# A change to a kernel

A Trainium2 kernel in raw Bass. Each change is traced through the code before it is run; then its result is given, and at the end why.

## The inputs

From the reference program:

~~~python
D_MODEL = 1024
BATCH = 1
SEQ = 512
DEPTH = 1
N_META = 16
D_MIX = 2 * D_MODEL
D_SSD = D_MIX // 2
SSD_HEAD_DIM = 64
SSD_HEADS = D_SSD // SSD_HEAD_DIM
SSD_GROUPS = 2
SSD_HEADS_PER_GROUP = SSD_HEADS // SSD_GROUPS
SSD_STATE = 128
SSD_CONV = 4
SSD_CHUNK = 256
D_XBC = D_SSD + 2 * SSD_GROUPS * SSD_STATE
D_S5 = D_MIX - D_SSD
S5_GROUP_WIDTH = 16
S5_GROUPS = D_S5 // S5_GROUP_WIDTH
S5_STATE = 64
D_FF = 4 * D_MODEL
D_IN_PROJ = D_SSD + D_XBC + SSD_HEADS + D_S5
NORM_EPS = 1e-5
DT_MIN = 0.001
DT_MAX = 0.1
_first_inputs = first_inputs
_narrow_inputs = first_inputs
DEPTH_2 = 2
CTX_LEN = 256
GRID_W = 64
CONV_DIM = 512
CONV_K = 31
NA_HEADS = 8
HEAD_DIM = 64
NA_DIM = NA_HEADS * HEAD_DIM
NA_KH_MAX = 8
NA_KW = 16
ROPE_THETA = 10000.0
FFN_DIM = 2816
FFN_CONV_K = 3
N_BRANCH = 2
EPS = 1e-6
GLU_END = 2 * CONV_DIM
QKV_END = GLU_END + 3 * NA_DIM
IN_DIM = QKV_END + N_BRANCH * D_MODEL
_drawn_inputs = setup_inputs
def setup_inputs(seed=0):
    out = dict(first_inputs(seed))
    for name, value in second_inputs(seed + 1).items():
        if name != "x":
            out[name + "_2"] = value
    return out
def setup_inputs(seed=0):
    import zlib
    import numpy as np
    out = dict(_drawn_inputs(seed))
    spreads = {}
    factors = {'lam_re': 6.675,
     'ctx_2': 2.748,
     'norm1_g_2': 8.0,
     'conv_dw_b_2': 8.0,
     'conv_ln_g_2': 8.0,
     'conv_ln_b_2': 8.0,
     'na_rpb_2': 8.0,
     'norm2_g_2': 6.392,
     'ffn_dw_b_2': 6.896,
     'final_norm_g_2': 2.837}
    for name, (base, spread) in spreads.items():
        noise = np.random.default_rng([zlib.crc32(name.encode()), seed]).standard_normal(out[name].shape)
        drawn = base * np.exp(spread * noise) if base else spread * noise
        out[name] = jnp.asarray(drawn.astype(out[name].dtype))
    for name, factor in factors.items():
        out[name] = (out[name] * factor).astype(out[name].dtype)
    return out
~~~

## The kernel

This version passes the check below. Parts that the changes do not touch are left out, as marked.

~~~python
import math
import numpy as np
import concourse.bass as bass
import concourse.mybir as mybir
from concourse.alu_op_type import AluOpType as ALU
F32 = mybir.dt.float32
F32R = mybir.dt.float32r
ACT = mybir.ActivationFunctionType
AX = mybir.AxisListType
P = 128
DM = 1024
NT = DM // P
SEQ, N_META = 512, 16
# ... lines 14 to 27 left out
CONV, KTAP = 512, 31
PADT = KTAP // 2
# ... lines 30 to 36 left out
R = 4
CREDIT = 4
U_U, U_DT, U_XBC, U_Z = 0, 8, 9, 21
U_OUT1, U_GLU, U_OUT2, U_FF = 29, 37, 53, 61
N_B1 = U_FF + 4 * 16
N_ADA = 2 * 48
U_ADA = U_GLU + R
N_LAYER = 20 + 24 + 8 + 16 + 8 + 16 + 8 + 12 + 8
N_UNITS = N_B1 + 3 * N_LAYER + 8
# ... lines 46 to 48 left out
def vec_layout():
    at = 0
    for name, n in ([("g_mix", 8), ("cw0", 12), ("cw1", 12), ("cw2", 12), ("cw3", 12), ("cb", 12),
                     ("dtb", 1), ("alog", 1), ("dskip", 8), ("g_ssd", 8), ("b_glu", 16), ("g_s5", 8),
                     ("g_mlp", 8), ("g_final", 8), ("gf2", 8), ("c", 16), ("eps5", 1), ("eps6", 1), ("halfpi", 1), ("one", 1)]
                    + [(f"{n}{l}", k) for l in range(2) for n, k in
                       (("bada", 48), ("n1", 8), ("n2", 8), ("dw", 4 * KTAP), ("dwb", 4), ("lng", 4), ("lnb", 4),
# ... lines 56 to 62 left out
class Steps:
    def __init__(self, sem, names, first=0):
        self.sem, self.names, self.n = sem, names, len(names)
        self.first, self.taken = first, 0
    def part(self, passes):
        s = Steps(self.sem, self.names, self.taken)
        self.taken += passes
        return s
    def credit(self, eng):
        eng.nop().then_inc(self.sem, CREDIT * self.n)
    def past(self, step, i=0, back=0):
        return (i + (self.first + CREDIT - back)) * self.n + self.names.index(step) + 1
def build(nc, A, out):
    base, K = 16640, 1024
    def at(name, shape, offset, dt=F32):
        assert base + offset + int(np.prod(shape[1:])) * 4 <= 229368, name
        return nc.alloc_sbuf_tensor_at(name, shape, dt, offset=base + offset, align_bytes=4)
# ... lines 80 to 87 left out
    whi = at("whi", [P, R, 8, P], 16 * K, F32R)
    wlo = at("wlo", [P, R, 8, P], 32 * K, F32R)
    O_H, O_HC, O_X = 48 * K, 64 * K, 72 * K
    res = at("res", [P, NT, SEQ], O_H)
    resc = at("resc", [P, NT, CTX], O_HC)
    XB = NT * TM * 4
    xhi = at("xhi", [P, NT, TM], O_X, F32R)
    xlo = at("xlo", [P, NT, TM], O_X + XB, F32R)
    O_HH = O_X + 2 * XB
    O_HL = O_HH + 16 * K
    hhi = at("hhi", [P, NT, SEQ], O_HH, F32R)
    hlo = at("hlo", [P, NT, SEQ], O_HL, F32R)
    O_C = O_HL + 16 * K
# ... lines 101 to 107 left out
    O_KC = O_M + 832 + 256
    kctx = at("kctx", [P, 4, CTX], O_KC)
    vctx = at("vctx", [P, 2, CONV], O_KC + 4 * K)
    SC = O_KC + 8 * K
    ps = nc.alloc_psum_tensor("ps", [P, 8, 512], F32)
# ... lines 113 to 120 left out
    def col(name, k=0):
        return vec[:, bass.ds(VEC[name][0] + k, 1)]
    def colr(name, n, k=0):
        return vec[:, VEC[name][0] + k:VEC[name][0] + k + n]
# ... lines 125 to 128 left out
    acc_free = [sem(f"acc_free{s}") for s in range(R)]
# ... lines 130 to 136 left out
    def loop(eng, n, body):
        if n == 1:
            body(0)
        else:
            with eng.Fori(0, n) as i:
                body(i)
# ... lines 143 to 146 left out
    def split_hi(act, g, i=0, rb=0):
        if g >= N_UNITS:
# ... lines 149 to 153 left out
    def split_lo(pool, g, i=0, rb=0):
        if g >= N_UNITS:
# ... lines 156 to 159 left out
    def pool_units(pool, U, n, per=4):
        def body(i):
            for j in range(per):
                split_lo(pool, U + j + R, i, per // R)
        loop(pool, n, body)
    def act_units(act, U, n, per=4):
# ... lines 166 to 168 left out
        loop(act, min(n, (N_UNITS - R - U) // per), body)
    def pe_unit(pe, g, i, rb, xh, xl, T, nk=8, ready=None, dual=False, wide=False, c0=0):
        s, rnd = slot(g, i, rb)
        pe.wait_ge(lo_done[s], raw_round(g if g < U_GLU else g + R, i, rb) + (1 if g < U_GLU else 0))
        pe.wait_ge(acc_free[s], rnd + 1)
        parts = [(s, 0, T)] if not wide else [(2 * s, 0, T)] if T <= 512 else [(2 * s, 0, HALF), (2 * s + 1, HALF, TM)]
        last = None
        for kt in range(nk):
            if ready is not None:
# ... lines 178 to 188 left out
    def read_out(g, i=0, rb=0, back=0):
        return slot(g, i, rb)[1] + 2 - back
    def all_freed(eng, U):
        for s in range(R):
            eng.wait_ge(acc_free[s], (U - 1 - s) // R + 2 if U > s else 1)
    NS = SC + 32 * K
# ... lines 195 to 202 left out
    def norm_act(act, n, src, T, eps, ready=None, split=True, shift=None, dst=None):
        for kt in range(NT):
            if ready is not None:
# ... lines 206 to 211 left out
        act.activation(flat(o, T), ps[:, 6:8, 0:HALF] if T > 512 else ps[:, 7, 0:T], ACT.Sqrt,
                                  bias=col(eps)).then_inc(n_root.sem, 1)
        if split:
            for kt in range(NT):
                act.wait_ge(n_t.sem, n_t.past("t", hi_before[n] + kt))
                b = shift(kt) if shift else 0.0
                act.activation((dst or (xhi, xlo))[0][:, kt, 0:T], ntt[:, kt % 2, 0:T], ACT.Identity, bias=b).then_inc(n_hi.sem, 1)
# ... lines 219 to 226 left out
    def norm_dve(dve, n, src, T, gain, split=True, shift=None, dst=None):
# ... lines 228 to 237 left out
        dve.reciprocal(r, r)
# ... lines 239 to 268 left out
    xin = at("xin", [P, NT, TM], O_HH)
    cin = at("cin", [P, 2, 3 + TM + 1], O_HH)
    cac = at("cac", [P, 2, TM], O_HH + 8 * (TM + 4))
    zs = at("zs", [P, NT, SEQ], O_HL)
    uT = at("uT", [P, NT, TM], SC)
    xbc = at("xbc", [P, XBC_TILES, NCH * CHUNK], SC + 4 * NT * TM)
# ... lines 275 to 281 left out
    s_conv = steps("conv", "conv")
# ... lines 283 to 295 left out
    def proj_act(act):
        def u_body(i):
            for j in range(4):
                s, rnd = slot(U_U + j, i, 1)
                act.wait_ge(unit_done[s], rnd + 2)
                act.activation(flat(uT[:, i * 4 + j], TM), acc(s, TM), ACT.Copy).then_inc(acc_free[s], 1)
# ... lines 302 to 305 left out
        act.activation(flat(dtx[:, :], TM), ps[0:16, 2 * s:2 * s + 2, 0:HALF], ACT.Identity, bias=col("dtb")[0:16]).then_inc(acc_free[s], 1)
        act.activation(sp1[:, 0:1], col("alog")[0:16], ACT.Exp).then_inc(s_dta.sem, 1)
        split_hi(act, U_DT + R)
        act.wait_ge(s_dtd.sem, s_dtd.past("absneg"))
        act.activation(dty[:, :], dty[:, :], ACT.Exp)
        act.drain()
        act.activation(dty[:, :], dty[:, :], ACT.Ln, bias=1.0).then_inc(s_dta.sem, 1)
        act.wait_ge(s_cz, 1)
        def x_body(i):
            for j in range(4):
# ... lines 316 to 318 left out
                act.wait_ge(s_conv.sem, s_conv.past("conv", m, 2))
                act.activation(flat(cin[:, j % 2, 3:3 + TM], TM), acc(s, TM), ACT.Copy).then_inc(acc_free[s], 1)
                split_hi(act, U_XBC + j + R, i, 1)
                act.wait_ge(s_conv.sem, s_conv.past("conv", m))
                act.activation(xbc[:, m, FRONT:], cac[:, j % 2], ACT.Silu).then_inc(s_xbc.sem, 1)
        loop(act, 3, x_body)
        def z_body(i):
            for j in range(4):
                s, rnd = slot(U_Z + j, i, 1)
                act.wait_ge(unit_done[s], rnd + 2)
                act.activation(zs[:, i * 4 + j], acc(s, SEQ), ACT.Silu).then_inc(acc_free[s], 1)
                split_hi(act, U_Z + j + R, i, 1)
        loop(act, 2, z_body)
    def proj_dve(dve):
# ... lines 333 to 335 left out
        dve.wait_ge(acc_free[U_DT % R], U_DT // R + 2)
# ... lines 337 to 347 left out
        def body(i):
            for j in range(4):
                m = i * 4 + j
                dve.wait_ge(acc_free[(U_XBC + j) % R], read_out(U_XBC + j, i, 1))
                dve.wait_ge(s_xbc.sem, s_xbc.past("x", m, 2))
                o = cac[:, j % 2]
                dve.tensor_scalar(o, cin[:, j % 2, 0:TM], col("cw0", m), col("cb", m), ALU.mult, ALU.add)
                for k in range(1, 4):
                    dve.drain()
                    ins = dve.scalar_tensor_tensor(o, cin[:, j % 2, k:k + TM], col(f"cw{k}", m), o, ALU.mult, ALU.add)
# ... lines 358 to 369 left out
    def ada_dve(dve):
        for l in range(2):
            b = colr(f"bada{l}", 48).unsqueeze(2).to_broadcast([P, 48, 2])
            dve.tensor_tensor(mod[:, l], mod[:, l], b, ALU.add)
        dve.drain()
        for l in range(2):
            for k, off in ((0, 8), (1, 32)):
                g = colr(f"n{k + 1}{l}", 8).unsqueeze(2).to_broadcast([P, 8, 2])
# ... lines 378 to 390 left out
    ce = at("ce", [P, 16, CHUNK], O_H + 8 * K)
    eb = at("eb", [P, 16, CHUNK], O_HH)
# ... lines 393 to 397 left out
    def ssd_pe(pe):
        all_freed(pe, U_OUT1)
        def body(c):
# ... lines 401 to 412 left out
            for h in range(16):
                last = pe.matmul(bc[:, h], ident[0:16, h:h + 1].to_broadcast([16, P]), ads[:, 0], start=True, stop=True)
# ... lines 415 to 427 left out
    def ssd_act(act):
        def body(c):
            act.wait_ge(d_p.sem, d_p.past("bc", c))
            act.wait_ge(d_v.sem, d_v.past("state", c, 1))
            act.activation(eb[:, :], bc, ACT.Exp).then_inc(d_a.sem, 1)
            act.wait_ge(d_v.sem, d_v.past("dl", c))
            act.activation(wd[:, :], wd[:, :], ACT.Exp).then_inc(d_a.sem, 1)
            act.activation(dte[:, :], dte[:, :], ACT.Exp).then_inc(d_a.sem, 1)
        loop(act, NCH, body)
    def ssd_pool(pool):
        def body(c):
# ... lines 439 to 441 left out
            for g in range(2):
                h = slice(8 * g, 8 * g + 8)
                ins = pool.tensor_tensor(ce[:, h], eb[:, h], xc[:, 10 + g].unsqueeze(1).to_broadcast([P, 8, CHUNK]), ALU.mult)
            ins.then_inc(d_g.sem, 1)
        loop(pool, NCH, body)
    def ssd_dve(dve):
# ... lines 448 to 451 left out
        def body(c):
            t = bass.ds(c * CHUNK, CHUNK)
# ... lines 454 to 462 left out
            dve.tensor_tensor(cbm[:, :], ps[:, 3, 0:256].rearrange("p (a b) -> p a b", a=2),
                                      tri.unsqueeze(1).to_broadcast([P, 2, CHUNK]), ALU.mult).then_inc(d_v.sem, 1)
            dve.drain()
            dve.tensor_tensor(xdt[:, :], ps[:, 0:2].rearrange("p a (h d) -> p (a h) d", d=HEAD),
                                      adt[:, 1].unsqueeze(2).to_broadcast([P, 16, HEAD]), ALU.mult).then_inc(d_v.sem, 1)
# ... lines 468 to 473 left out
            dve.tensor_tensor(xe[:, :], xdt[:, :], dte[:, :].unsqueeze(2).to_broadcast([P, 16, HEAD]), ALU.mult).then_inc(d_v.sem, 1)
            for g in range(2):
                h = slice(8 * g, 8 * g + 8)
                ins = dve.tensor_tensor(wd[:, h], wd[:, h], cbm[:, g].unsqueeze(1).to_broadcast([P, 8, CHUNK]), ALU.mult)
            ins.then_inc(d_v.sem, 1)
            dve.wait_ge(d_p.sem, d_p.past("y", c))
            for m in range(8):
                ins = dve.scalar_tensor_tensor(Y[:, m, t], xc[:, m], col("dskip", m),
# ... lines 482 to 484 left out
            dve.tensor_tensor(st[:, :], st[:, :], eb[:, :, CHUNK - 1:].to_broadcast([P, 16, HEAD]), ALU.mult)
# ... lines 486 to 495 left out
    def add_pe(pe, U, n, xh, xl, T, nk=8, ready=None):
        if ready is not None:
# ... lines 498 to 500 left out
    def add_dve(dve, U, n, dst, T, gate=None):
        def body(i):
            for j in range(4):
# ... lines 504 to 507 left out
                if gate is None:
# ... lines 509 to 511 left out
                ins.then_inc(acc_free[s], 1)
        loop(dve, n, body)
        dve.drain()
    Z1, Z2, ZB = O_HC, SC + 4 * NT * TM, O_KC
# ... lines 516 to 560 left out
    def s5_param_act(act):
        act.wait_ge(s_5in, 48)
        act.wait_ge(s_yg.sem, s_yg.past("gated"))
        act.activation(q(LS), q(LS), ACT.Exp).then_inc(e_pa.sem, 1)
        act.wait_ge(e_pv.sem, e_pv.past("ls"))
        act.activation(q(MG), q(X1), ACT.Exp)
        act.activation(q(M8), q(X1), ACT.Exp, scale=8.0).then_inc(e_pa.sem, 1)
        act.wait_ge(e_pv.sem, e_pv.past("angle"))
        act.activation(q(SN), q(RR), ACT.Sin)
        act.activation(q(CN), q(Q1), ACT.Sin, bias=col("halfpi"), scale=-1.0).then_inc(e_pa.sem, 1)
    def s5_param_dve(dve):
# ... lines 572 to 602 left out
        dve.reciprocal(q(DEN), q(DEN))
# ... lines 604 to 614 left out
        wide = lambda x: x.unsqueeze(2).to_broadcast([P, NPAIR, 16])
        cmul(dve, bbar[:, 0], bbar[:, 1], (bc5[:, 0], bc5[:, 1]), (wide(q(CR)), wide(q(CI))), ta, tb)
        for a, n in ((1, 1), (2, 2), (4, 4)):
            ta, tb = (t[:, 0:n * NPAIR].rearrange("p (a b) -> p a b", a=n) for t in (t1, t2))
            b = tuple(pw[:, r, a].unsqueeze(1).to_broadcast([P, n, NPAIR]) for r in range(2))
# ... lines 620 to 627 left out
        while n < NB:
            m = min(n, NB - n)
            for c0 in range(0, m, 16):
                w = min(16, m - c0)
                ta, tb = (t[:, 0:NPAIR * w].rearrange("p (a b) -> p a b", a=NPAIR) for t in (t1, t2))
                b = tuple(q(E8 + r).unsqueeze(2).to_broadcast([P, NPAIR, w]) for r in range(2))
# ... lines 634 to 639 left out
    def s5_dve(dve):
        def body(i):
            pr = bass.ds(i * 4, 4)
# ... lines 643 to 646 left out
            pk = tuple(pw[:, r, 0:8, pr].rearrange("p k q -> p q k").unsqueeze(3).to_broadcast([P, 4, 8, 16]) for r in range(2))
            bb = tuple(bbar[:, r, pr].unsqueeze(2).to_broadcast([P, 4, 8, 16]) for r in range(2))
            cmul(dve, ba[:, 0], ba[:, 1], bb, pk, ta, tb)
            ta, tb = (t[:, 0:576].rearrange("p (q k h) -> p q k h", q=4, k=9) for t in (t1, t2))
            pk = tuple(pw[:, r, 0:9, pr].rearrange("p k q -> p q k").unsqueeze(3).to_broadcast([P, 4, 9, 16]) for r in range(2))
            cc = tuple(bc5[:, 2 + r, pr].unsqueeze(2).to_broadcast([P, 4, 9, 16]) for r in range(2))
# ... lines 653 to 671 left out
            dve.tensor_tensor(dd[:, :], ident[0:16, 0:16].unsqueeze(1).to_broadcast([16, 8, 16]),
                              d5[:, bass.ds(i * 8, 8)].unsqueeze(2).to_broadcast([16, 8, 16]), ALU.mult)
# ... lines 674 to 677 left out
            dve.tensor_copy(dec[:, :, 1:], pm[:, M8, pr].unsqueeze(2).to_broadcast([P, 4, NB - 1]))
# ... lines 679 to 711 left out
            dve.tensor_copy(mod[:, :].rearrange("p l m c -> p (l m c)")[:, bass.ds(i * 24, 24)], ps[:, 3, 0:24]).then_inc(s_ac, 1)
            dve.drain()
        loop(dve, NT, body)
    def s5_pe(pe):
        pe.wait_ge(s_m0, 1)
        all_freed(pe, U_GLU)
# ... lines 718 to 796 left out
    sgl = at("sgl", [P, 2, SEQ], SC + 16 * K)
    s5o = at("s5o", [P, NT, SEQ], SC)
    def pairs_pe(pe, U, n, xh, xl, T):
        loop(pe, n, lambda i: [pe_unit(pe, U + j, i, 1, xh, xl, T) for j in range(4)])
    def glu_act(act):
        act.wait_ge(f_v.sem, f_v.past("lo", NT - 1))
        def body(i):
            for j in range(2):
                split_hi(act, U_GLU + 2 * j + R, i, 1)
                s, rnd = slot(U_GLU + 2 * j + 1, i, 1)
                act.wait_ge(unit_done[s], rnd + 2)
                act.wait_ge(acc_free[(U_GLU + 2 * j) % R], read_out(U_GLU + 2 * j, i, 1, 1))
                act.activation(sgl[:, j], ps[:, s, :], ACT.Sigmoid, bias=col("b_glu", i * 2 + j + 8)).then_inc(acc_free[s], 1)
                split_hi(act, U_GLU + 2 * j + 1 + R, i, 1)
        loop(act, 4, body)
    def glu_dve(dve):
        def body(i):
            for j in range(2):
                s, rnd = slot(U_GLU + 2 * j, i, 1)
                dve.wait_ge(unit_done[s], rnd + 2)
                dve.wait_ge(acc_free[(U_GLU + 2 * j + 1) % R], read_out(U_GLU + 2 * j + 1, i, 1))
                ins = dve.scalar_tensor_tensor(s5o[:, i * 2 + j], ps[:, s, :], col("b_glu", i * 2 + j), sgl[:, j], ALU.add, ALU.mult)
                ins.then_inc(acc_free[s], 1)
            dve.drain()
        loop(dve, 4, body)
    rl = at("rl", [P, 2, SEQ], SC)
    m_v, m_h, m_l = steps("mlp_square", "v"), steps("mlp_hi", "hi"), steps("mlp_lo", "lo")
    rv = at("rv", [P, 2, SEQ], SC + 4 * K)
# ... lines 825 to 836 left out
    def mlp_act(act):
        act.wait_ge(n_hi.sem, n_hi.past("hi", hi_before[NORM["mlp"]] + NT - 1))
        def chunk(c):
            for m in range(8):
# ... lines 841 to 844 left out
                ins.then_inc(acc_free[s], 1)
                split_hi(act, U_FF + m + R, c, 4)
                act.wait_ge(m_v.sem, m_v.past("v", c * 8 + m))
                act.activation(hhi[:, m], rv[:, m % 2], ACT.Copy).then_inc(m_h.sem, 1)
            for m in range(8):
                split_hi(act, U_FF + 8 + m + R, c, 4)
        loop(act, 4, chunk)
    def mlp_dve(dve):
        def chunk(c):
            for m in range(8):
                dve.wait_ge(acc_free[(U_FF + m) % R], read_out(U_FF + m, c, 4))
                dve.wait_ge(m_h.sem, m_h.past("hi", c * 8 + m, 2))
                dve.tensor_tensor(rv[:, m % 2], rl[:, m % 2], rl[:, m % 2], ALU.mult).then_inc(m_v.sem, 1)
                dve.wait_ge(m_h.sem, m_h.past("hi", c * 8 + m))
                dve.tensor_tensor(hlo[:, m], rv[:, m % 2], hhi[:, m].bitcast(F32), ALU.subtract).then_inc(m_l.sem, 1)
                if m % 2:
                    dve.drain()
            for m in range(8):
                s, rnd = slot(U_FF + 8 + m, c, 4)
                dve.wait_ge(unit_done[s], rnd + 2)
                ins = dve.tensor_tensor(res[:, m], res[:, m], ps[:, s, :], ALU.add)
                ins.then_inc(acc_free[s], 1)
            dve.drain()
        loop(dve, 4, chunk)
    qT = at("qT", [P, 4, SEQ], SC)
    kT = at("kT", [P, 4, 6 * P], SC + 8 * K)
    vT = at("vT", [P, 6, CONV], SC + 20 * K)
    pex = at("pex", [P, 2, SEQ], O_HH)
    pT = at("pT", [P, 2, SEQ], O_HH + 4 * K)
    osb = at("osb", [P, 4, CONV], SC + 40 * K + 768)
    sm = at("sm", [P, 3, 2], SC + 48 * K + 768)
    biasb = at("biasb", [P, 2, 4, 2 * P], O_HH + 8 * K)
    qst = at("qst", [P, SEQ], O_HL + 8 * K)
    kst = at("kst", [P, 6 * P], O_HL + 10 * K)
    kcs = at("kcs", [P, CTX], O_HL + 13 * K)
    raw = at("raw", [P, 2, SEQ], O_HL + 8 * K)
# ... lines 881 to 887 stand in the diff
    mlo = at("mlo", [P, NT, SEQ], SC + 16 * K, F32R)
    gt = at("gt", [P, 2 * NT, SEQ], SC)
    mv = at("mv", [P, 2, SEQ], SC + 40 * K)
# ... lines 891 to 898 stand in the diff
    class Pass:
        def __init__(self, key, layer, lat, U):
            self.key, self.l, self.lat, self.U = key, layer, lat, U
            self.bias0 = 64 * layer
            self.T = SEQ if lat else CTX
            self.res = res if lat else resc
            self.ci = 0 if lat else 1
            full, nu = self.U != U_KV, 4 * 2 * (4 if lat else 2)
            def s(name, *names, passes):
                if name not in shared:
                    shared[name] = steps(name, *names)
                return shared[name].part(passes if full or name[:3] in ("qk_", "v_r", "v_t", "v_d") else 0)
            nq = 8 if full else 4
            self.q_p = s("qk_rot", "rot", passes=nq if lat else 0)
            self.q_v = s("qk_done", "q", passes=nq)
            self.v_p, self.v_v = (
# ... lines 915 to 920 stand in the diff
                s(f"attn_{k}", k, passes=nu) for k in ("scores", "max", "exp", "turned", "copied", "values", "out"))
            self.o_p, self.o_a, self.o_v = (s(f"aout_{k}", k, passes=4) for k in ("t", "hi", "lo"))
            self.m_v, self.m_h = s("merge_v", "v", "lo", passes=8), s("merge_h", "hi", passes=8)
            self.f_a, self.f_v, self.f_h = (s("ffn_a", "a", "g", passes=22), s("ffn_v", "h", "lo", passes=22),
                                            s("ffn_s", "silu", "hi", passes=22))
        def src(self, kt):
            return self.res[:, kt, 0:self.T]
        def gain(self, k):
            return lambda kt: gm[:, self.l, k, kt, self.ci:self.ci + 1]
        def modv(self, part):
            return lambda kt: mod[:, self.l, bass.ds(part * 8 + kt, 1), self.ci]
        def norm(self, k):
            return NORM[f"{self.key}{'ab'[k]}"]
    def grid(ap):
        return ap.rearrange("p (r c) -> p c r", r=GH)
    def bycol(ap):
        return ap.rearrange("p (c r) -> p c r", r=GH)
    def inproj_pe(pe, p, glu=True):
        n0 = p.norm(0)
        for kt in range(NT):
            pe.wait_ge(n_lo.sem, n_lo.past("lo", hi_before[n0] + kt))
        if glu:
            loop(pe, 2, lambda i: [pe_unit(pe, p.U + j, i, 1, xhi, xlo, p.T) for j in range(4)])
        Uq, nq = (p.U + 8, 8) if glu else (p.U, 4)
        if glu:
# ... lines 946 to 950 left out
            def rotate(i, m, j):
                pe.wait_ge(acc_free[(Uq + j) % R], read_out(Uq + j, i, 1))
                pe.wait_ge(p.q_v.sem, p.q_v.past("q", m, 2))
# ... lines 954 to 959 left out
        for j in range(4):
            pe_unit(pe, Uv + j, 0, 0, xhi, xlo, p.T)
            pe.wait_ge(acc_free[(Uv + j) % R], read_out(Uv + j))
# ... lines 963 to 967 left out
    def inproj_act(act, p, glu=True):
        T = p.T
        if glu:
            def gb(i):
                for j in range(2):
# ... lines 973 to 976 left out
                    act.wait_ge(acc_free[(p.U + 2 * j) % R], read_out(p.U + 2 * j, i, 1, 1))
                    act.activation(gs[:, j, 0:T], ps[:, s, 0:T], ACT.Sigmoid).then_inc(acc_free[s], 1)
                    split_hi(act, p.U + 2 * j + 1 + R, i, 1)
            loop(act, 2, gb)
            def qb(i):
                for j in range(4):
# ... lines 983 to 985 left out
                    act.wait_ge(p.q_v.sem, p.q_v.past("q", m, 2))
                    ins = act.activation(raw[:, j % 2, 0:T], ps[:, s, 0:T], ACT.Copy)
                    ins.then_inc(acc_free[s], 1)
# ... lines 989 to 991 left out
        else:
            for j in range(4):
                s, rnd = slot(p.U + j)
                act.wait_ge(unit_done[s], rnd + 2)
                if j >= 2:
                    act.wait_ge(p.q_v.sem, p.q_v.past("q", j - 2))
                ins = act.activation(raw[:, j % 2, 0:T], ps[:, s, 0:T], ACT.Copy)
                ins.then_inc(acc_free[s], 1)
                split_hi(act, p.U + j + R)
            Uv = p.U + 4
        for j in range(4):
# ... lines 1003 to 1008 left out
            ins.then_inc(acc_free[s], 1)
            split_hi(act, Uv + j + R)
    def inproj_dve(dve, p, glu=True):
        T = p.T
        if glu:
            dve.memset(ub[:, :, 0:PADT], 0.0)
            dve.memset(ub[:, :, PADT + T:2 * PADT + T], 0.0)
            def gb(i):
                for j in range(2):
# ... lines 1018 to 1020 left out
                    dve.wait_ge(acc_free[(p.U + 2 * j + 1) % R], read_out(p.U + 2 * j + 1, i, 1))
                    ins = dve.tensor_tensor(ub[:, m, PADT:PADT + T], ps[:, s, 0:T], gs[:, j, 0:T], ALU.mult)
                    ins.then_inc(acc_free[s], 1)
            loop(dve, 2, gb)
        if p.lat:
            for part, dst in ((0, qT), (1, kT)):
                def qb(j2, part=part, dst=dst):
                    for jj in range(2):
# ... lines 1029 to 1041 left out
                            dve.drain()
                            for m_, (lo, hi) in MIX.items():
                                dve.tensor_copy(dst[:, j, m_ * P:m_ * P + 64], dst[:, j, lo * P:lo * P + 64])
                                ins = dve.tensor_copy(dst[:, j, m_ * P + 64:m_ * P + P], dst[:, j, hi * P + 64:hi * P + P])
                        ins.then_inc(p.q_v.sem, 1)
                        dve.drain()
                loop(dve, 2, qb)
        else:
            for m in range(8 if glu else 4):
                dve.wait_ge(acc_free[(p.U + (8 if glu else 0) + m) % R], read_out(p.U + (8 if glu else 0) + m))
                k = m - 4 if glu else m
                dve.tensor_copy(qT[:, m, 0:T] if k < 0 else kctx[:, k], raw[:, m % 2, 0:T]).then_inc(p.q_v.sem, 1)
        for j in range(4):
            dve.wait_ge(p.v_p.sem, p.v_p.past("t", j))
            v = ps[:, 6 + j % 2, 0:T].rearrange("p (b d) -> p b d", d=P)
            c = slice(j * P, (j + 1) * P)
            if p.lat:
                dve.tensor_copy(vT[:, 0:2, c], v[:, 0:2])
                ins = dve.tensor_copy(vT[:, 4:6, c], v[:, 2:4])
            else:
                ins = dve.tensor_copy(vctx[:, :, c], v)
            ins.then_inc(p.v_v.sem, 1)
        dve.drain()
        if p.lat:
            for m_, (lo, hi) in MIX.items():
# ... lines 1067 to 1083 stand in the diff
            dve.drain()
            ins = dve.tensor_tensor(a, a, co[:, m, 0:T], ALU.add)
        ins.then_inc(p.c_v.sem, 1)
        dve.wait_ge(p.c_p.sem, p.c_p.past("mu"))
        ins = dve.tensor_tensor(cn_(p), co[:, :, 0:T], ps[:, 7, 0:T].unsqueeze(1).to_broadcast([P, 4, T]), ALU.subtract)
        ins.then_inc(p.c_v.sem, 1)
        dve.wait_ge(p.c_a.sem, p.c_a.past("sq"))
        dve.tensor_tensor(a, lsq[:, 0, 0:T], lsq[:, 1, 0:T], ALU.add)
        for m in (2, 3):
            dve.drain()
            ins = dve.tensor_tensor(a, a, lsq[:, m, 0:T], ALU.add)
        ins.then_inc(p.c_v.sem, 1)
        dve.wait_ge(p.c_a.sem, p.c_a.past("root"))
        r = lrs[:, 0:T]
        dve.reciprocal(r, r)
        dve.drain()
        for m in range(4):
            ins = dve.scalar_tensor_tensor(lsq[:, m, 0:T], cn[:, m, 0:T], colr(f"lng{l}", 1, m), r, ALU.mult, ALU.mult)
        ins.then_inc(p.c_v.sem, 1)
        dve.wait_ge(p.c_a.sem, p.c_a.past("hi"))
        dve.tensor_tensor(hlo[:, 0:4, 0:T], cn_(p), hhi[:, 0:4, 0:T].bitcast(F32), ALU.subtract).then_inc(p.c_lo.sem, 1)
    def cn_(p):
        return cn[:, :, 0:p.T]
    def conv_act(act, p):
        T, l = p.T, p.l
# ... lines 1109 to 1111 left out
        act.activation(lrs[:, 0:T], ps[:, 7, 0:T], ACT.Sqrt, bias=col("eps6")).then_inc(p.c_a.sem, 1)
        act.wait_ge(p.c_v.sem, p.c_v.past("lo"))
        for m in range(4):
            ins = act.activation(cn[:, m, 0:T], lsq[:, m, 0:T], ACT.Silu, bias=colr(f"lnb{l}", 1, m))
# ... lines 1116 to 1118 left out
    def conv_pe(pe, p):
        T = p.T
        pe.wait_ge(p.c_v.sem, p.c_v.past("acc"))
        pe.matmul(ps[:, 7, 0:T], ones512, lmu[:, 0:T], start=True, stop=True).then_inc(p.c_p.sem, 1)
        pe.wait_ge(p.c_v.sem, p.c_v.past("t"))
        pe.matmul(ps[:, 7, 0:T], ones512, lmu[:, 0:T], start=True, stop=True).then_inc(p.c_p.sem, 1)
    def attn(p):
        return (4, SEQ, 4) if p.lat else (2, CTX, 2)
    def attn_pe(pe, p):
        nj, W, nb = attn(p)
        n = 2 * nj
        all_freed(pe, p.U + 20)
        def body(hp):
            pe.wait_ge(p.a_st.sem, p.a_st.past("st", hp))
            def scores(u):
                h, j = u // nj, u % nj
                d = slice(64 * h, 64 * h + 64)
                pe.wait_ge(p.a_exp.sem, p.a_exp.past("exp", hp * n + u, 2))
                qq = qst[d, j * P:(j + 1) * P]
                if p.lat:
                    w0 = WIN_AT[j] * P
                    pe.matmul(ps[:, 4 + u % 2, 0:2 * P], qq, kst[d, w0:w0 + 2 * P], start=True, stop=True)
                    last = pe.matmul(ps[:, 4 + u % 2, 2 * P:W], qq, kcs[d, :], start=True, stop=True)
                else:
                    last = pe.matmul(ps[:, 4 + u % 2, 0:W], qq, kcs[d, :], start=True, stop=True)
                last.then_inc(p.a_s.sem, 1)
            def turn(u):
                pe.wait_ge(p.a_exp.sem, p.a_exp.past("exp", hp * n + u))
                pe.wait_ge(p.a_pt.sem, p.a_pt.past("copied", hp * n + u, 2))
                for b in range(nb):
                    last = pe.transpose(ps[:, 6 + u % 2, b * P:(b + 1) * P], pex[:, u % 2, b * P:(b + 1) * P], ident)
                last.then_inc(p.a_turn.sem, 1)
            def values(u):
                h, j = u // nj, u % nj
                pe.wait_ge(p.a_pt.sem, p.a_pt.past("copied", hp * n + u))
                pe.wait_ge(p.a_out.sem, p.a_out.past("out", hp * n + u, 2))
                for b in range(nb):
                    c = bass.ds(hp * P + 64 * h, 64)
# ... lines 1157 to 1161 left out
            for u in range(n + 1):
                if u < n:
                    turn(u)
                if u + 2 < n:
                    scores(u + 2)
                if u:
                    values(u - 1)
        pe.wait_ge(p.v_v.sem, p.v_v.past("v", 3))
        loop(pe, 4, body)
        for m in range(4):
            pe.wait_ge(p.a_out.sem, p.a_out.past("out", 4 * n - 1))
            if m >= 2:
                pe.wait_ge(p.o_v.sem, p.o_v.past("lo", m - 2))
            for j in range(nj):
                last = pe.transpose(ps[:, 6 + m % 2, j * P:(j + 1) * P], osb[:, j, m * P:(m + 1) * P], ident)
            last.then_inc(p.o_p.sem, 1)
        pe.wait_ge(p.o_v.sem, p.o_v.past("lo", 3))
    def attn_act(act, p):
        nj, W, nb = attn(p)
        n = 2 * nj
        act.wait_ge(p.v_p.sem, p.v_p.past("t", 3))
        def body(hp):
            if p.lat:
                act.wait_ge(p.a_max.sem, p.a_max.past("max", hp * n, 1))
                act.dma_start(biasb[:, :], A["attn_bias"][p.l, hp]).then_inc(s_bias, 16)
            def exps(u):
                act.wait_ge(p.a_max.sem, p.a_max.past("max", hp * n + u))
                act.wait_ge(p.a_out.sem, p.a_out.past("out", hp * n + u, 2))
                act.activation(pex[:, u % 2, 0:W], ps[:, 4 + u % 2, 0:W], ACT.Exp, bias=sm[:, 0, u % 2:u % 2 + 1],
                               accum_out=sm[:, 1, u % 2:u % 2 + 1]).then_inc(p.a_exp.sem, 1)
            exps(0)
            for u in range(n):
                if u + 1 < n:
                    exps(u + 1)
                act.wait_ge(p.a_turn.sem, p.a_turn.past("turned", hp * n + u))
                act.wait_ge(p.a_pv.sem, p.a_pv.past("values", hp * n + u, 2))
                act.activation(pT[:, u % 2, 0:W], ps[:, 6 + u % 2, 0:W], ACT.Copy).then_inc(p.a_pt.sem, 1)
        loop(act, 4, body)
        for m in range(4):
            act.wait_ge(p.o_p.sem, p.o_p.past("t", m))
            src = ps[:, 6 + m % 2, 0:p.T]
            o = hhi[:, 4 + m, 0:p.T]
            act.activation(grid(o) if p.lat else o, bycol(src) if p.lat else src, ACT.Copy).then_inc(p.o_a.sem, 1)
    def attn_dve(dve, p):
        nj, W, nb = attn(p)
        n = 2 * nj
        def body(hp):
            dve.wait_ge(p.a_s.sem, p.a_s.past("scores", hp * n, 1))
            dve.tensor_scalar(qst[:, 0:p.T], qT[:, hp, 0:p.T], DH ** -0.5, None, ALU.mult)
            if p.lat:
                dve.tensor_copy(kst[:, :], kT[:, hp])
            dve.tensor_copy(kcs[:, :], kctx[:, hp]).then_inc(p.a_st.sem, 1)
            if p.lat:
                dve.wait_ge(s_bias, p.bias0 + (hp + 1) * 16)
            def top(u):
                h, j = u // nj, u % nj
                dve.wait_ge(p.a_s.sem, p.a_s.past("scores", hp * n + u))
                dve.wait_ge(p.a_exp.sem, p.a_exp.past("exp", hp * n + u, 2))
                if p.lat:
                    w = ps[:, 4 + u % 2, 0:2 * P]
                    dve.tensor_tensor(w, w, biasb[:, h, j], ALU.add)
                    dve.drain()
                dve.tensor_reduce(sm[:, 0, u % 2:u % 2 + 1], ps[:, 4 + u % 2, 0:W], AX.X, ALU.max, negate=True).then_inc(p.a_max.sem, 1)
            def outp(u):
                h, j = u // nj, u % nj
                dve.wait_ge(p.a_exp.sem, p.a_exp.past("exp", hp * n + u))
                dve.reciprocal(sm[:, 2, u % 2:u % 2 + 1], sm[:, 1, u % 2:u % 2 + 1])
                dve.drain()
                dve.wait_ge(p.a_pv.sem, p.a_pv.past("values", hp * n + u))
                dve.tensor_scalar(osb[:, j, bass.ds(hp * P + 64 * h, 64)], ps[:, u % 2, 0:64],
                                               sm[:, 2, u % 2:u % 2 + 1], None, ALU.mult).then_inc(p.a_out.sem, 1)
            top(0)
            top(1)
            for u in range(n):
                if u + 2 < n:
                    top(u + 2)
                outp(u)
            dve.drain()
        loop(dve, 4, body)
        for m in range(4):
            dve.wait_ge(p.o_a.sem, p.o_a.past("hi", m))
            src = ps[:, 6 + m % 2, 0:p.T]
            o, h = hlo[:, 4 + m, 0:p.T], hhi[:, 4 + m, 0:p.T].bitcast(F32)
            if p.lat:
                o, h, src = grid(o), grid(h), bycol(src)
            dve.tensor_tensor(o, src, h, ALU.subtract).then_inc(p.o_v.sem, 1)
    def gates_pe(pe, p):
        pe.wait_ge(p.a_out.sem, p.a_out.past("out", 4 * 2 * attn(p)[0] - 1))
        loop(pe, 4, lambda i: [pe_unit(pe, p.U + 20 + j, i, 1, xhi, xlo, p.T) for j in range(4)])
    def gates_act(act, p):
        def body(i):
            for j in range(4):
                s, rnd = slot(p.U + 20 + j, i, 1)
                act.wait_ge(unit_done[s], rnd + 2)
                act.activation(gt[:, i * 4 + j, 0:p.T], ps[:, s, 0:p.T], ACT.Sigmoid).then_inc(acc_free[s], 1)
                split_hi(act, p.U + 20 + j + R, i, 1)
        loop(act, 4, body)
    def merge_pe(pe, p):
        pe.wait_ge(p.c_lo.sem, p.c_lo.past("lo"))
        loop(pe, 2, lambda i: [pe_unit(pe, p.U + 36 + j, i, 1, hhi, hlo, p.T, dual=True) for j in range(4)])
    def merge_act(act, p):
        def body(i):
            for j in range(4):
                m = i * 4 + j
                split_hi(act, p.U + 36 + j + R, i, 1)
                act.wait_ge(p.m_v.sem, p.m_v.past("v", m))
                act.activation(mhi[:, m, 0:p.T], mv[:, j % 2, 0:p.T], ACT.Copy).then_inc(p.m_h.sem, 1)
        loop(act, 2, body)
    def merge_dve(dve, p):
        T = p.T
        all_freed(dve, p.U + 36)
        def body(i):
            for j in range(4):
# ... lines 1275 to 1279 left out
                dve.tensor_tensor(ga, ps[:, s + R, 0:T], ga, ALU.mult).then_inc(acc_free[s], 1)
# ... lines 1281 to 1286 left out
    def ffn_units(p):
        U = p.U + 52
# ... lines 1289 to 1295 left out
        for U, D, t0, n in ffn_units(p):
# ... lines 1297 to 1300 left out
    def ffn_act(act, p):
        T, l = p.T, p.l
        for U, D, t0, n in ffn_units(p):
            def body(i):
                for j in range(2):
                    t = i * 2 + (t0 + j)
                    for k, name in enumerate("ag"):
# ... lines 1308 to 1310 left out
                        act.activation(fa[:, j, k, 0:T], ps[:, s, 0:T], ACT.Identity,
                                                 scale=col(f"fw1{l}", t + 22 * k), bias=col(f"fb{l}", t + 22 * k)).then_inc(p.f_a.sem, 1)
                        split_hi(act, U + 2 * j + k + R, i, 1)
                    act.wait_ge(acc_free[(U + 2 * j + 1) % R], read_out(U + 2 * j + 1, i, 1))
# ... lines 1315 to 1319 left out
    def ffn_dve(dve, p, last=False):
        T, l = p.T, p.l
        for U, D, t0, n in ffn_units(p):
            def body(i):
                for j in range(2):
                    t = i * 2 + (t0 + j)
                    for k, name in enumerate("ag"):
# ... lines 1327 to 1329 left out
                        dve.scalar_tensor_tensor(o[:, 1:T], ps[:, s, 0:T - 1], col(f"fw0{l}", t + 22 * k), o[:, 1:T], ALU.mult, ALU.add)
                        dve.drain()
                        ins = dve.scalar_tensor_tensor(o[:, 0:T - 1], ps[:, s, 1:T], col(f"fw2{l}", t + 22 * k), o[:, 0:T - 1], ALU.mult, ALU.add)
                        ins.then_inc(acc_free[s], 1)
# ... lines 1334 to 1340 left out
    passes = [Pass("c0", 0, False, N_B1), Pass("l0", 0, True, N_B1 + N_LAYER),
              Pass("c1", 1, False, U_KV), Pass("l1", 1, True, U_KV + 8)]
    assert N_UNITS == U_KV + 8 + N_LAYER
    added = {"c0b": N_B1 + 44, "c1a": N_B1 + N_LAYER - 8, "l0b": N_B1 + N_LAYER + 44,
# ... lines 1345 to 1347 left out
    def ready_of(name):
        def ready(eng, kt):
# ... lines 1350 to 1353 left out
            else:
                eng.wait_ge(acc_free[(added[name] + kt) % R], read_out(added[name] + kt))
        return ready
    def norm_all(eng, p, k):
        name = p.key + "ab"[k]
# ... lines 1359 to 1365 left out
    g1 = lambda name: (lambda kt: colr(name, 1, kt))
    rsrc = lambda kt: res[:, kt]
    with nc.Block() as setup:
        @setup.gpsimd
        def _(pool):
            for s in every_steps:
                s.credit(pool)
            for s in range(R):
                pool.nop().then_inc(unit_done[s], 1)
                pool.nop().then_inc(acc_free[s], 1)
            pool.nop().then_inc(f_d, 128)
    with nc.Block() as block:
        @block.sync
        def _(sp):
# ... lines 1380 to 1400 left out
            segment(U_ADA, U_ADA, N_B1 - U_ADA)
            segment(N_B1, N_B1, N_LAYER)
            segment(N_B1 + N_LAYER, N_B1, N_LAYER)
            segment(U_KV, N_B1 + N_LAYER + 12, 8)
            segment(U_KV + 8, N_B1 + N_LAYER, N_LAYER)
# ... lines 1406 to 1409 left out
        def _(pe):
# ... lines 1411 to 1421 left out
            pairs_pe(pe, U_GLU, 4, hhi, hlo, SEQ)
# ... lines 1423 to 1427 left out
            for p in passes:
                full = p.key != "c1"
# ... lines 1430 to 1441 left out
        def _(act):
            act.wait_ge(s_cst, 32)
            act.activation(cs[:, :], colr("c", 16).rearrange("p (k c) -> p k c", c=2), ACT.Silu).then_inc(s_cs, 1)
# ... lines 1445 to 1462 left out
            norm_act(act, NORM["s5"], lambda kt: s5o[:, kt], SEQ, "eps5", ready=lambda e, kt: e.wait_ge(acc_free[(U_GLU + 2 * kt) % R], read_out(U_GLU + 2 * kt)))
            act_units(act, U_OUT2, 2)
            norm_act(act, NORM["mlp"], rsrc, SEQ, "eps5", ready=lambda e, kt: e.wait_ge(acc_free[(U_OUT2 + kt) % R], read_out(U_OUT2 + kt)))
            mlp_act(act)
            norm_act(act, NORM["final1"], rsrc, SEQ, "eps5", ready=lambda e, kt: e.wait_ge(acc_free[(N_B1 - 8 + kt) % R], read_out(N_B1 - 8 + kt)), split=False)
            act.dma_start(resc[:, :], A["ctxT"]).then_inc(s_c, 16)
            for p in passes:
                full = p.key != "c1"
# ... lines 1471 to 1480 left out
            norm_act(act, NORM["final2"], rsrc, SEQ, "eps6", ready=lambda e, kt: e.wait_ge(acc_free[(N_UNITS - 8 + kt) % R], read_out(N_UNITS - 8 + kt)), split=False)
        @block.vector
        def _(dve):
# ... lines 1484 to 1495 left out
            norm_dve(dve, NORM["s5"], lambda kt: s5o[:, kt], SEQ, g1("g_s5"))
            add_dve(dve, U_OUT2, 2, res, SEQ)
            norm_dve(dve, NORM["mlp"], rsrc, SEQ, g1("g_mlp"))
            mlp_dve(dve)
            norm_dve(dve, NORM["final1"], rsrc, SEQ, g1("g_final"), split=False)
            dve.drain()
            for p in passes:
                full = p.key != "c1"
                norm_all("dve", p, 0)(dve)
                inproj_dve(dve, p, full)
                if full:
                    attn_dve(dve, p)
                    conv_dve(dve, p)
                    merge_dve(dve, p)
                    add_dve(dve, p.U + 44, 2, p.res, p.T, gate=p.modv(2))
                    norm_all("dve", p, 1)(dve)
                    ffn_dve(dve, p)
            norm_dve(dve, NORM["final2"], rsrc, SEQ, g1("gf2"), split=False)
        @block.gpsimd
        def _(pool):
            for g in range(R):
                split_lo(pool, g)
            pool_units(pool, U_U, 2)
            split_lo(pool, U_DT + R)
# ... lines 1520 to 1526 stand in the diff
    c[:, CONST["ident"]:][:, :P] = np.eye(P)
    c[:, CONST["ones"]:][:, :P] = 1 / DM
    c[:, CONST["ones512"]:][:, :P] = 1 / CONV
    c[:, CONST["tri"]:][:, :P] = i[:, None] <= i[None, :]
    r = np.zeros((P, P))
    for m in range(P):
        if m % 32 < 16:
            r[m + 16, m] = -1
        else:
            r[m - 16, m] = 1
    c[:, CONST["rot"]:][:, :P] = r
    half = DH // 2
    inv = (np.float32(10000.0) ** (-np.arange(0, half, 2, dtype=np.float32) / half)).astype(np.float32)
    t = np.arange(SEQ)
    pos = np.where((i % DH < half)[:, None], (t // GW)[None], (t % GW)[None]).astype(np.float32)
    ang = (pos * inv[i % 16][:, None]).astype(np.float32)
    c[:, CONST["cos"]:][:, :SEQ] = np.cos(ang)
    c[:, CONST["sin"]:][:, :SEQ] = np.sin(ang)
    c[0:16, CONST["keep"]:] = np.arange(NCH * CHUNK) % CHUNK != 0
    return c
def tiles(w):
    k, m = w.shape
    return w.reshape(k // P, P, m // P, P).transpose(2, 1, 0, 3)
def unit_stream(a):
# ... lines 1551 to 1576 left out
    assert len(units) == N_B1
    for l in range(2):
# ... lines 1579 to 1584 left out
        co, na = tiles(a["w_conv_out_2"][l]), tiles(a["w_na_out_2"][l])
        for m in range(20, 36):
            add(w[m])
        for m in range(NT):
            add(np.concatenate([co[m], na[m]], 1))
# ... lines 1590 to 1599 left out
def packed_vectors(a):
# ... lines 1601 to 1606 left out
    for name, key in (("g_mix", "g_mix"), ("cb", "conv_b"), ("g_ssd", "g_ssd"), ("b_glu", "b_glu"), ("g_s5", "g_s5"), ("g_mlp", "g_mlp")):
        put(name, a[key][0])
# ... lines 1609 to 1620 left out
    for l in range(2):
# ... lines 1622 to 1624 left out
        put(f"dw{l}", a["conv_dw_2"][l])
        put(f"dwb{l}", a["conv_dw_b_2"][l])
# ... lines 1627 to 1668 left out
    A = {k: nc.dram_tensor(k, v.shape, F32, kind="ExternalInput").ap() for k, v in arrays.items()}
# ... lines 1670 to 1674 left out
~~~

## The check

Each version is built for the chip and then run in the instruction-level simulator with its race detector on. The run must end, and the outputs must be finite and agree with the reference within bounds. A version can fail by a data race, a semaphore race, a deadlock, NaN or inf, wrong values, a read of memory that it has not written, or a refusal by the build. The simulator fills memory that was never written with NaN and refuses most reads of bytes that still belong to an earlier tile. The race detector takes semaphore waits and drains, with what follows from them, as order. Queue order serves between TensorE's matmuls and transposes, except in the row-tile case below; on another engine it does not order a compute instruction's write after an earlier compute instruction's read, whatever the distance. It also counts as data races, when nothing orders them, two engines on one PSUM bank and 32-partition quadrant, reads included; two matmuls from different row tiles of one tiling mode into one bank and quadrant; and two Pool instructions in which different Q7 cores both read or both write the same 16 partitions, the cores being counted from each operand's start partition. A wait on an engine's compute instruction covers its earlier compute instructions. Most reads of SBUF or PSUM bytes last written under another tensor's name are refused, padding included.

## Change 1, to the kernel above

~~~diff
--- before.py
+++ after.py
@@ -881,7 +881,7 @@
     rt = at("rt", [P, 2, SEQ], O_HL + 12 * K)
     vraw = at("vraw", [P, 2, SEQ], O_HH + 8 * K)
     ub = at("ub", [P, 4, SEQ + 2 * PADT], SC + 32 * K)
-    co = at("co", [P, 4, SEQ], O_HH)
+    co = at("co", [P, 4, SEQ], O_HL)
     cn = at("cn", [P, 4, SEQ], SC + 32 * K)
     gs = at("gs", [P, 2, SEQ], O_HH + 8 * K)
     mhi = at("mhi", [P, NT, SEQ], SC, F32R)
@@ -891,8 +891,8 @@
     fa = at("fa", [P, 2, 2, SEQ], SC)
     fs = at("fs", [P, 2, 2, SEQ], SC + 8 * K)
     lsq = at("lsq", [P, 4, SEQ], SC + 40 * K)
-    lmu = at("lmu", [P, SEQ], O_HL)
-    lrs = at("lrs", [P, SEQ], O_HL + 2 * K)
+    lmu = at("lmu", [P, SEQ], SC)
+    lrs = at("lrs", [P, SEQ], SC + 2 * K)
     s_bias = sem("attn_bias_landed")
     shared = {}
     U_KV = N_B1 + 2 * N_LAYER
@@ -915,6 +915,7 @@
                 s("v_turned", "t", passes=4), s("v_done", "v", passes=4))
             self.c_v = s("conv_v", "acc", "cen", "t", "lo", passes=1)
             self.c_a, self.c_p = s("conv_a", "sq", "root", "y", "hi", passes=1), s("conv_p", "mu", "var", passes=1)
+            self.c_g = s("conv_taps", "conv", passes=1)
             self.c_lo = s("conv_lo", "lo", passes=1)
             self.a_st = s("attn_staged", "st", passes=4)
             self.a_s, self.a_max, self.a_exp, self.a_turn, self.a_pt, self.a_pv, self.a_out = (
@@ -1067,17 +1068,22 @@
                 dve.tensor_copy(vT[0:64, m_], vT[0:64, lo])
                 dve.tensor_copy(vT[64:P, m_], vT[64:P, hi])
             dve.drain()
-    def conv_dve(dve, p):
+    def conv_pool(pool, p):
         T, l = p.T, p.l
+        pool.wait_ge(acc_free[(p.U + 6) % R], read_out(p.U + 6))
         for m in range(4):
-            dve.tensor_scalar(co[:, m, 0:T], ub[:, m, 0:T], col(f"dw{l}", m), col(f"dwb{l}", m), ALU.mult, ALU.add)
-        dve.drain()
+            pool.tensor_scalar(co[:, m, 0:T], ub[:, m, 0:T], col(f"dw{l}", m), col(f"dwb{l}", m), ALU.mult, ALU.add)
+        pool.drain()
         def tap(k):
             for m in range(4):
                 o = co[:, m, 0:T]
-                dve.scalar_tensor_tensor(o, ub[:, m, bass.ds(k + 1, T)], col(f"dw{l}", k * 4 + 4 + m), o, ALU.mult, ALU.add)
-            dve.drain()
-        loop(dve, KTAP - 1, tap)
+                pool.scalar_tensor_tensor(o, ub[:, m, bass.ds(k + 1, T)], col(f"dw{l}", k * 4 + 4 + m), o, ALU.mult, ALU.add)
+            pool.drain()
+        loop(pool, KTAP - 1, tap)
+        pool.nop().then_inc(p.c_g.sem, 1)
+    def conv_dve(dve, p):
+        T, l = p.T, p.l
+        dve.wait_ge(p.c_g.sem, p.c_g.past("conv"))
         a = lmu[:, 0:T]
         dve.tensor_tensor(a, co[:, 0, 0:T], co[:, 1, 0:T], ALU.add)
         for m in (2, 3):
@@ -1520,7 +1526,14 @@
             pool_units(pool, U_XBC, 5)
             ssd_pool(pool)
             pool_units(pool, U_OUT1, 2)
-            pool_units(pool, U_GLU, (N_UNITS - R - U_GLU) // R)
+            pool_units(pool, U_GLU, (N_B1 - U_GLU) // R)
+            for p in passes:
+                if p.key == "c1":
+                    pool_units(pool, p.U, 2)
+                else:
+                    pool_units(pool, p.U, 5)
+                    conv_pool(pool, p)
+                    pool_units(pool, p.U + 20, 24 if p is passes[-1] else 25)
 def consts():
     c = np.zeros((P, NCONST), np.float32)
     i = np.arange(P)
~~~

### Trace

1. The hunks, in order.
 - `co` moves from `O_HH` to `O_HL`, 4*512*4 = 8 KiB.
 - `lmu` and `lrs` move from `O_HL` to `SC` and `SC + 2K`, 2 KiB each.
 - `c_g`, a new one-name step semaphore with one pass per full pass, is added.
 - The tap loop moves from `conv_dve` to the new `conv_pool`. It reads `ub` and `vec`, writes `co`, waits on `acc_free` and increments `c_g`. `conv_dve` now starts with a wait on `c_g`.
 - Pool's single long `pool_units` loop is cut per pass, with `conv_pool` between two pieces.

2. `co` at its new address: does anything use `O_HL..O_HL+8K` while Pool works?
 - Pool starts after the GLU units and, since the splits of U+20..U+23 stand before it, after the q/k/v units, so it overlaps the end of the q/k/v part and attention.
 - In `O_HL` those phases use `raw` at +8K..12K, `rt` +12K..16K, `qst` +8K..10K, `kst` +10K..13K and `kcs` +13K..14K. The end of `attn_dve` writes `hlo[:, 4 + m]`, from +8K up.
 - All start at +8K, where `co` ends. No overlap.

3. `hlo[:, 0:4]` does lie on `co`. Its write is the last line of `conv_dve`, after `act.wait`-fed steps. `co` is last read in the `cn_(p)` subtraction, which increments `c_v` ("cen").
 - DVE then waits for `c_a` "sq", "root" and "hi" before writing `hlo`. The "lo" increment of `c_v` comes later than the `co` read on the same engine. `conv_act` prints `act.wait_ge(p.c_v.sem, p.c_v.past("lo"))` before its SiLU and "hi", and a wait on an engine's compute instruction covers its earlier compute instructions.
 - The write after read is ordered.

4. First Pool write of `co` against earlier users of `O_HL`. TensorE read `hlo` in the previous pass's merge and FFN. Pool waits `acc_free[(p.U + 6) % R]` at `read_out(p.U + 6)`.
 - That increment is DVE's `ins.then_inc(acc_free[s], 1)` on unit U+4i+2j with i=1, j=1, so U+6. DVE reads `ps[:, s]` there, a product of TensorE's later matmul. TensorE work starts and completes in program order, so earlier reads of `hlo` are past.

5. Is `ub` complete at that wait? m is 0, 1, 2, 3 for units U, U+2, U+4, U+6, and two memsets precede. The wait is on the last of the DVE writes, so both pads and all four m are covered.
 - Bytes read: for k = 0 columns 1..T, for k = 29 columns 30..T+29. Row length T+30. In bounds. The coefficient `k * 4 + 4 + m` reaches 29*4+4+3 = 123 of 4*31 = 124 columns.

6. Does attention overwrite `ub` while Pool still reads it? `ub` is 4*542*4 = 8672 bytes, SC+32768..SC+41440.
 - `vT` ends at 20K+12K = SC+32K. `osb` starts at SC+40K+768 = SC+41728. Both clear.
 - `cn` (SC+32K) and `lsq` (SC+40K) overlap `ub`, but `cn` is written by DVE after the `c_g` wait and `lsq` belongs to the "sq" step behind "cen". The next pass's `ub` writes come after that same DVE wait.

7. Pool's own ordering. In `tap` the four instructions touch different m; `o` is both input and output of one instruction. Successive taps are parted by `pool.drain()`, as is the initial `tensor_scalar`. Every operand starts at partition 0, so each Q7 core stays on its own 16 partitions.
 - No operand is in PSUM, which GpSimd cannot access by the Trainium skill's PSUM page. For a two-input multiply-add with a pointer scalar on Pool, the Trainium skill does not say whether the build takes it; this stays a small residue.

8. Signal of completion. `pool.nop().then_inc(p.c_g.sem, 1)` would be unsafe alone: the PSUM page warns that a nop's increment can fire with work in flight. Here the loop body's last line is `pool.drain()`, so the engine is idle first.
 - Values: `credit` adds 4; c0 waits (0+0+4)*1+0+1 = 5, reached by the first increment. l0 waits 6, l1 waits 7. c1 has `passes=0` since "con" is not in the exempt list, and it neither increments nor waits. Matches.

9. Unit counts. N_B1 = 61+64 = 125; (125-37)/4 = 22 bodies split units 41..128, ending at N_B1+3.
 - N_LAYER = 120. c0: 5 bodies split U+4..U+23, then 25 split U+24..U+123, that is, l0's first four. l0 likewise ends at U_KV+3. c1 with 2 bodies splits U_KV+4..U_KV+11, the first four of l1. l1: 5, then 24 bodies, ending at U+119 = N_UNITS-1.
 - The old count (N_UNITS-4-37)//4 covers the same range. None skipped or doubled.

10. Can Pool in `conv_pool` block the others for ever? Before it, U+20..U+23 are split; these need TensorE past U+16..U+19 and Act's `split_hi(act, Uv + j + R)`, all inside the input projection. Attention uses no weight units. `conv_pool` waits only on U+6, long freed. TensorE may stall at U+24, but Pool gets there without help. No cycle.

11. `lmu`/`lrs` at SC..SC+4K. Users there in the passes: `qT` (SC..8K), `gt` (SC..32K), `mhi` (SC..16K), `fa`.
 - `qT` is read by DVE in `attn_dve`; its loop ends in `dve.drain()` before `conv_dve` writes `lmu`. Closed.
 - `gt[:, 0]` and `gt[:, 1]` sit exactly on `lmu` and `lrs`. `gates_act` writes them and `merge_dve` reads them. If Act ran the gates before `conv_act`, `lmu` would race with `gt` or destroy it: `conv_dve` waits on `c_g` alone, and `gates_pe` needs only attention's "out". If the gates follow `conv_act`, all is ordered.
 - The calls stand in lines 1430-1441 and 1471-1480, which are left out.

12. What the printed lines say of that order. `merge_dve` opens with `all_freed(dve, p.U + 36)`, which orders DVE's reads of `gt` after the gates. With gates first on Act, DVE's wait for `c_a` "hi" would already cover them; with convolution first, it would not. That leans to convolution first.
 - Against it, the old scratch (`cn`, `lsq`, `lmu`, `lrs`) kept clear of `gt`'s 32 KiB. The lean is modest.
 - Under convolution first: the second `conv_pe` read of `lmu` is done before Act's "root"; DVE's last `lrs` read precedes "lo"; Act waits for "lo" before anything later. `gt` then overwrites dead bytes.

13. Weighing. Counts, `co`, `ub`, `c_g` and the drain all close. The riskiest new access is DVE's `lmu` write on `gt`'s first 2 KiB. It closes through `act.wait_ge(p.c_v.sem, p.c_v.past("lo"))` if `gates_act` follows `conv_act`; otherwise a data race would be met first. The forecast is a narrow pass.

Verdict before the run: it passes the check (chance of passing: 56 in 100).

### Result

The version was refused by the build.

~~~text
ValueError: I-17146: Engine Pool is invalid for TensorScalarPtr instruction. Must be DVE. A scalar_tensor_tensor runs only on the Vector engine (DVE), and the compiler refuses the program. Use nc.vector.scalar_tensor_tensor
  line 1535, in _: conv_pool(pool, p)
  line 1082, in conv_pool: loop(pool, KTAP - 1, tap)
  line 142, in loop: body(i)
  line 1080, in tap: pool.scalar_tensor_tensor(o, ub[:, m, bass.ds(k + 1, T)], col(f"dw{l}", k * 4 + 4 + m), o, ALU.mult, ALU.add)
~~~

## Trying a fix

The message names line 1080, `pool.scalar_tensor_tensor(...)` in `tap`: that form runs only on DVE. The change's move of the taps to Pool set it off, the question step 7 left as a residue. The two-pointer `pool.tensor_scalar` lines before line 1082 had been accepted. Pool therefore needs a product, a drain and an add, plus a product buffer. `O_HL + 14K..16K` lies past `kcs`; `rt` used it earlier and `hlo[:, 7]` takes it after attention. Pool is to start after `v_done`, and DVE must await `c_g` before its closing `hlo` writes. Steps 11 and 12 also left `lmu` and `lrs` dependent on whether `gt` is written later. At `O_HH` they meet only dead `pex` and the later `hhi[:, 0:2]`, whichever order the gates take.

~~~diff
--- before.py
+++ after.py
@@ -892,6 +892,7 @@
     fs = at("fs", [P, 2, 2, SEQ], SC + 8 * K)
     lsq = at("lsq", [P, 4, SEQ], SC + 40 * K)
-    lmu = at("lmu", [P, SEQ], SC)
-    lrs = at("lrs", [P, SEQ], SC + 2 * K)
+    lmu = at("lmu", [P, SEQ], O_HH)
+    lrs = at("lrs", [P, SEQ], O_HH + 2 * K)
+    tapm = at("tapm", [P, SEQ], O_HL + 14 * K)
     s_bias = sem("attn_bias_landed")
     shared = {}
@@ -1071,5 +1072,5 @@
     def conv_pool(pool, p):
         T, l = p.T, p.l
-        pool.wait_ge(acc_free[(p.U + 6) % R], read_out(p.U + 6))
+        pool.wait_ge(p.v_v.sem, p.v_v.past("v", 3))
         for m in range(4):
             pool.tensor_scalar(co[:, m, 0:T], ub[:, m, 0:T], col(f"dw{l}", m), col(f"dwb{l}", m), ALU.mult, ALU.add)
@@ -1078,6 +1079,8 @@
             for m in range(4):
                 o = co[:, m, 0:T]
-                pool.scalar_tensor_tensor(o, ub[:, m, bass.ds(k + 1, T)], col(f"dw{l}", k * 4 + 4 + m), o, ALU.mult, ALU.add)
-            pool.drain()
+                pool.tensor_scalar(tapm[:, 0:T], ub[:, m, bass.ds(k + 1, T)], col(f"dw{l}", k * 4 + 4 + m), None, ALU.mult)
+                pool.drain()
+                pool.tensor_tensor(o, o, tapm[:, 0:T], ALU.add)
+                pool.drain()
         loop(pool, KTAP - 1, tap)
         pool.nop().then_inc(p.c_g.sem, 1)
@@ -1245,4 +1248,5 @@
             dve.drain()
         loop(dve, 4, body)
+        dve.wait_ge(p.c_g.sem, p.c_g.past("conv"))
         for m in range(4):
             dve.wait_ge(p.o_a.sem, p.o_a.past("hi", m))
~~~

Pool now uses `tensor_scalar`, which the build took before line 1082, and `tensor_tensor`, which `ssd_pool` uses. Drains order each product, add and reuse of `tapm`. Pool's new wait needs only input projection units up to U+19, already split, so no cycle forms. The risks are left-out users of the moved bytes, the register-held pointer column on Pool, and a race hidden until now. A pass is more likely than not. Chance of passing: 70 in 100.

The patched version passed the check.

The run confirms that Pool's taps, split into `pool.tensor_scalar`, drain and `pool.tensor_tensor`, build and pass; it was not run on a chip. The patch cures the refusal and keeps all four rows on Pool. It gives up the wait on U+6: Pool now waits for `v_done`. The wait in `attn_dve` holds back the closing `hlo` writes, and makes the one opening `conv_dve` redundant. The move of `lmu` and `lrs` was made because the call order of gates and convolution is left out; whether it was needed was not tested alone.

## Why change 1 failed

The build decides the case by instruction and engine: its message allows a `scalar_tensor_tensor` on the Vector engine alone. Operands, addresses and semaphores play no part: the message names only the instruction and its engine, and the instruction is refused when the loop body is emitted. Before the change the same call was made on `dve`, and the printed arithmetic on Pool was the `pool.tensor_tensor` of `ssd_pool`.

On a chip. The build refuses this version, so no program exists and nothing reaches a chip.

The trace in hindsight. Step 7 went wrong. It reached the deciding question, whether the build takes the fused multiply-add on Pool, and set it aside as "a small residue". Step 13 then weighed the order of gates and convolution as the main risk. Every printed `scalar_tensor_tensor` in the passing kernel is called on `dve`, while the printed Pool compute is `pool.tensor_tensor` in `ssd_pool`. The Trainium skill's GPSIMD page names `tensor_tensor`, `tensor_copy`, `memset` and `iota` among that engine's operations. That proves nothing alone: `pool.tensor_scalar` had no more support in the printed lines, and the build took it. Both forms needed the check.

Step 8 counts the `c_g` waits rightly, and the patched version keeps those counts. The possible clash of `lmu` with `gt` in step 11 is not settled by any run: the first version was refused before it ran, and the patched version has `lmu` and `lrs` at `O_HH`, clear of `gt`.

To carry over. When a change moves an instruction to another engine, check that this very instruction exists there before tracing any ordering; by the message here, `scalar_tensor_tensor` is Vector-only.
